# Projection order inside each attention group changed from K, V, Q to V, K, Q, with the matching PSUM bank rotation and semaphore waits

A Trainium2 kernel in raw Bass, reviewed for correctness before it was run.

## The reference

~~~python
import math
import jax, jax.numpy as jnp
from jax import lax
import numpy as np
D_MODEL = 1024
BATCH = 1
SEQ = 1024
DEPTH = 1
HEAD_DIM = 128
ATTN_GROUPS = ((128, 1), (512, 4), (2048, 16))
N_GROUPS = 3
HEADS_PER_GROUP = 4
ATTN_QKV_W = N_GROUPS * HEADS_PER_GROUP * HEAD_DIM
ATTN_OUT = HEADS_PER_GROUP * HEAD_DIM
CONV_CH = 512
CONV_WIDTH = 31
N_MEM = 256
N_XHEADS = 4
XATTN_W = N_XHEADS * HEAD_DIM
N_BRANCH = 3
D_FF = 2816
FFN_CONV_WIDTH = 3
N_BUCKETS = 32
MAX_DISTANCE = 2048
N_REL_HEADS = N_GROUPS * HEADS_PER_GROUP
RMS_EPS = 1e-6
LN_EPS = 1e-5
N_IN = 3 * ATTN_QKV_W + 2 * CONV_CH + XATTN_W + N_BRANCH * D_MODEL
IN_SPLITS = (ATTN_QKV_W, 2 * ATTN_QKV_W, 3 * ATTN_QKV_W,
             3 * ATTN_QKV_W + CONV_CH, 3 * ATTN_QKV_W + 2 * CONV_CH,
             3 * ATTN_QKV_W + 2 * CONV_CH + XATTN_W)
kernel_name = "hybrid_gated_dilated_conformer_block"
def rms_norm(x, w, eps=RMS_EPS):
    xf = x.astype(jnp.float32)
    y = xf * lax.rsqrt(jnp.mean(xf * xf, axis=-1, keepdims=True) + eps)
    return (y * w.astype(jnp.float32)).astype(x.dtype)
def layer_norm(x, w, b, eps=LN_EPS):
    xf = x.astype(jnp.float32)
    mu = jnp.mean(xf, axis=-1, keepdims=True)
    xc = xf - mu
    y = xc * lax.rsqrt(jnp.mean(xc * xc, axis=-1, keepdims=True) + eps)
    return (y * w.astype(jnp.float32) + b.astype(jnp.float32)).astype(x.dtype)
def causal_depthwise_conv(x, w, b):
    K, C = w.shape
    y = lax.conv_general_dilated(
        x, w[:, None, :].astype(x.dtype), window_strides=(1,), padding=[(K - 1, 0)],
        dimension_numbers=("NWC", "WIO", "NWC"), feature_group_count=C)
    return y + b.astype(x.dtype)
def t5_bucket(dist):
    max_exact = N_BUCKETS // 2
    d = jnp.maximum(dist.astype(jnp.float32), 1.0)
    large = max_exact + (jnp.log(d / max_exact) / math.log(MAX_DISTANCE / max_exact)
                         * (N_BUCKETS - max_exact)).astype(jnp.int32)
    large = jnp.minimum(large, N_BUCKETS - 1)
    return jnp.where(dist < max_exact, dist, large)
def dilated_window_attention(q, k, v, bias_cols, window, dilation):
    B, S, H, Dh = q.shape
    n = window // dilation
    span = n * dilation
    s_pad = -(-S // span) * span
    nb = s_pad // span
    def to_blocks(a):
        a = jnp.pad(a, ((0, 0), (0, s_pad - S), (0, 0), (0, 0)))
        a = a.reshape(B, nb * n, dilation, H, Dh).transpose(0, 2, 1, 3, 4)
        return a.reshape(B, dilation, nb, n, H, Dh)
    def with_prev(a):
        prev = jnp.pad(a, ((0, 0), (0, 0), (1, 0), (0, 0), (0, 0), (0, 0)))[:, :, :-1]
        return jnp.concatenate([prev, a], axis=3)
    qb = to_blocks(q)
    kk = with_prev(to_blocks(k))
    vv = with_prev(to_blocks(v))
    qi = jnp.arange(n)[:, None]
    kj = jnp.arange(2 * n)[None, :]
    step = qi + n - kj
    band = (step >= 0) & (step <= n)
    not_before_start = (jnp.arange(nb)[:, None, None] > 0) | (kj[None] >= n)
    mask = band[None] & not_before_start
    bucket = t5_bucket(jnp.clip(step, 0, None) * dilation)
    bias = jnp.transpose(bias_cols[bucket].astype(jnp.float32), (2, 0, 1))
    scores = jnp.einsum("brnqhd,brnkhd->brnhqk", qb, kk).astype(jnp.float32) * (Dh ** -0.5) + bias
    scores = jnp.where(mask[:, None], scores, -jnp.inf)
    m = jnp.max(scores, axis=-1, keepdims=True)
    p = jnp.exp(scores - m)
    l = jnp.sum(p, axis=-1, keepdims=True)
    o = jnp.einsum("brnhqk,brnkhd->brnqhd", p.astype(v.dtype), vv).astype(jnp.float32)
    l_t = jnp.swapaxes(l[..., 0], 3, 4)
    lse_t = jnp.swapaxes((m + jnp.log(l))[..., 0], 3, 4)
    o = o / l_t[..., None]
    def from_blocks(a):
        a = a.reshape(B, dilation, nb * n, H, -1).transpose(0, 2, 1, 3, 4)
        return a.reshape(B, s_pad, H, -1)[:, :S]
    return from_blocks(o), from_blocks(lse_t[..., None])[..., 0]
def memory_cross_attention(zq, mem, mem_norm_w, w_mem_kv, xq_norm_w, xk_norm_w):
    B, S, _ = zq.shape
    mem_n = rms_norm(mem, mem_norm_w)
    kv = mem_n @ w_mem_kv
    mk, mv = jnp.split(kv, 2, axis=-1)
    mk = rms_norm(mk.reshape(B, -1, N_XHEADS, HEAD_DIM), xk_norm_w)
    mv = mv.reshape(B, -1, N_XHEADS, HEAD_DIM)
    q = rms_norm(zq.reshape(B, S, N_XHEADS, HEAD_DIM), xq_norm_w)
    s = jnp.einsum("bshd,bmhd->bhsm", q, mk).astype(jnp.float32) * (HEAD_DIM ** -0.5)
    p = jax.nn.softmax(s, axis=-1).astype(mv.dtype)
    o = jnp.einsum("bhsm,bmhd->bshd", p, mv)
    return o.reshape(B, S, XATTN_W)
def setup_inputs(seed: int = 0) -> dict:
    key = jax.random.key(seed)
    ks = iter(jax.random.split(key, 32))
    nrm = lambda shape, scale: scale * jax.random.normal(next(ks), shape, jnp.float32)
    L = DEPTH
    return {
        "x": nrm((BATCH, SEQ, D_MODEL), 1.0),
        "mem": nrm((BATCH, N_MEM, D_MODEL), 1.0),
        "rel_bias_table": nrm((N_BUCKETS, N_REL_HEADS), 0.2),
        "attn_norm_w": 1.0 + nrm((L, D_MODEL), 0.02),
        "w_in": nrm((L, D_MODEL, N_IN), D_MODEL ** -0.5),
        "b_gate": nrm((L, N_BRANCH * D_MODEL), 0.02),
        "q_norm_w": 1.0 + nrm((L, N_GROUPS, HEAD_DIM), 0.02),
        "k_norm_w": 1.0 + nrm((L, N_GROUPS, HEAD_DIM), 0.02),
        "w_attn_o": nrm((L, ATTN_OUT, D_MODEL), ATTN_OUT ** -0.5),
        "conv_dw_w": nrm((L, CONV_WIDTH, CONV_CH), CONV_WIDTH ** -0.5),
        "conv_dw_b": nrm((L, CONV_CH), 0.02),
        "conv_ln_w": 1.0 + nrm((L, CONV_CH), 0.02),
        "conv_ln_b": nrm((L, CONV_CH), 0.02),
        "w_conv_o": nrm((L, CONV_CH, D_MODEL), CONV_CH ** -0.5),
        "mem_norm_w": 1.0 + nrm((L, D_MODEL), 0.02),
        "w_mem_kv": nrm((L, D_MODEL, 2 * XATTN_W), D_MODEL ** -0.5),
        "xq_norm_w": 1.0 + nrm((L, HEAD_DIM), 0.02),
        "xk_norm_w": 1.0 + nrm((L, HEAD_DIM), 0.02),
        "w_cross_o": nrm((L, XATTN_W, D_MODEL), XATTN_W ** -0.5),
        "w_out": nrm((L, D_MODEL, D_MODEL), D_MODEL ** -0.5),
        "ffn_norm_w": 1.0 + nrm((L, D_MODEL), 0.02),
        "w_up": nrm((L, D_MODEL, 2 * D_FF), D_MODEL ** -0.5),
        "ffn_conv_w": nrm((L, FFN_CONV_WIDTH, 2 * D_FF), FFN_CONV_WIDTH ** -0.5),
        "ffn_conv_b": nrm((L, 2 * D_FF), 0.02),
        "w_down": nrm((L, D_FF, D_MODEL), D_FF ** -0.5),
    }
def reference(x, mem, rel_bias_table, attn_norm_w, w_in, b_gate, q_norm_w, k_norm_w, w_attn_o,
              conv_dw_w, conv_dw_b, conv_ln_w, conv_ln_b, w_conv_o, mem_norm_w, w_mem_kv,
              xq_norm_w, xk_norm_w, w_cross_o, w_out, ffn_norm_w, w_up, ffn_conv_w, ffn_conv_b,
              w_down):
    B, S, _ = x.shape
    h = x
    for l in range(DEPTH):
        xn = rms_norm(h, attn_norm_w[l])
        z = xn @ w_in[l]
        zq, zk, zv, zc_val, zc_gate, zx_q, zg = jnp.split(z, IN_SPLITS, axis=-1)
        q = rms_norm(zq.reshape(B, S, N_GROUPS, HEADS_PER_GROUP, HEAD_DIM), q_norm_w[l][:, None, :])
        k = rms_norm(zk.reshape(B, S, N_GROUPS, HEADS_PER_GROUP, HEAD_DIM), k_norm_w[l][:, None, :])
        v = zv.reshape(B, S, N_GROUPS, HEADS_PER_GROUP, HEAD_DIM)
        outs, lses = [], []
        for g, (win, dil) in enumerate(ATTN_GROUPS):
            cols = rel_bias_table[:, g * HEADS_PER_GROUP:(g + 1) * HEADS_PER_GROUP]
            o_g, lse_g = dilated_window_attention(q[:, :, g], k[:, :, g], v[:, :, g], cols, win, dil)
            outs.append(o_g)
            lses.append(lse_g)
        wts = jax.nn.softmax(jnp.stack(lses), axis=0)
        attn = jnp.sum(wts[..., None] * jnp.stack(outs), axis=0).astype(x.dtype)
        y_attn = attn.reshape(B, S, ATTN_OUT) @ w_attn_o[l]
        u = zc_val * jax.nn.sigmoid(zc_gate)
        u = causal_depthwise_conv(u, conv_dw_w[l], conv_dw_b[l])
        u = jax.nn.silu(layer_norm(u, conv_ln_w[l], conv_ln_b[l]))
        y_conv = u @ w_conv_o[l]
        y_cross = memory_cross_attention(zx_q, mem, mem_norm_w[l], w_mem_kv[l],
                                         xq_norm_w[l], xk_norm_w[l]) @ w_cross_o[l]
        gates = jax.nn.sigmoid((zg + b_gate[l]).astype(jnp.float32)).astype(x.dtype)
        gates = gates.reshape(B, S, N_BRANCH, D_MODEL)
        merged = gates[:, :, 0] * y_attn + gates[:, :, 1] * y_conv + gates[:, :, 2] * y_cross
        h = h + merged @ w_out[l]
        hn = rms_norm(h, ffn_norm_w[l])
        up = causal_depthwise_conv(hn @ w_up[l], ffn_conv_w[l], ffn_conv_b[l])
        a, gt = jnp.split(up, 2, axis=-1)
        h = h + (jax.nn.silu(gt) * a) @ w_down[l]
    return h
_drawn_inputs = setup_inputs
def setup_inputs(seed=0):
    import zlib
    import numpy as np
    out = dict(_drawn_inputs(seed))
    spreads = {}
    factors = {'rel_bias_table': 4.21,
     'attn_norm_w': 6.904,
     'b_gate': 8.0,
     'q_norm_w': 8.0,
     'k_norm_w': 8.0,
     'conv_dw_b': 22.068,
     'conv_ln_w': 33.485,
     'conv_ln_b': 35.491,
     'mem_norm_w': 8.0,
     'xq_norm_w': 8.0,
     'xk_norm_w': 8.0,
     'ffn_norm_w': 15.25,
     'ffn_conv_b': 15.006}
    for name, (base, spread) in spreads.items():
        noise = np.random.default_rng([zlib.crc32(name.encode()), seed]).standard_normal(out[name].shape)
        drawn = base * np.exp(spread * noise) if base else spread * noise
        out[name] = __import__('jax').numpy.asarray(drawn.astype(out[name].dtype))
    for name, factor in factors.items():
        out[name] = (out[name] * factor).astype(out[name].dtype)
    return out
~~~

## The kernel before

This version passed the check below.

Parts that the change does not touch are left out, as marked.

~~~python
import math
from contextlib import ExitStack
import numpy as np
import concourse.bass as bass
from concourse import mybir
F32 = mybir.dt.float32
F32R = mybir.dt.float32r
ALU = mybir.AluOpType
ACT = mybir.ActivationFunctionType
AX = mybir.AxisListType
P = 128
S = 1024
D = 1024
NT = S // P
KT = D // P
CW = 512
HD = 128
NH = 4
NG = 3
DIL = (1, 4, 16)
STEPS = 128
SPACING = (1, 4, 8)
CONV_W = 31
CONV_CH = 512
FT = CONV_CH // P
N_MEM = 256
MT = N_MEM // P
D_FF = 2816
NU = D_FF // P
N_BUCKETS = 32
MAX_DISTANCE = 2048
RMS_EPS = 1e-6
LN_EPS = 1e-5
MASKED = -1e30
RING = 8
LINE = 384
V_ATTN_NORM = 0
V_MEM_NORM = V_ATTN_NORM + KT
V_FFN_NORM = V_MEM_NORM + KT
V_GATE_B = V_FFN_NORM + KT
V_QNORM = V_GATE_B + 3 * KT
V_KNORM = V_QNORM + NG
V_XQ = V_KNORM + NG
V_XK = V_XQ + 1
V_DW_B = V_XK + 1
V_LN_W = V_DW_B + FT
V_LN_B = V_LN_W + FT
ROWS_A = V_LN_B + FT
V_FB = ROWS_A
V_FW = V_FB + 2 * NU
V_DW = V_FW + 3 * 2 * NU
NV = V_DW + FT * CONV_W
assert ROWS_A + 2 * NU <= P and NV <= CW
V_QS = NV
NVECS = NV + NG + 1
SLOTS_GROUP = 3 * RING
BASE_MEM = 0
BASE_ATT = BASE_MEM + 2 * RING
BASE_GLU = BASE_ATT + NG * SLOTS_GROUP
BASE_CROSS = BASE_GLU + 2 * RING
SLOTS_BRANCH = 3 * RING
BASE_BRANCH = BASE_CROSS + RING
BASE_WOUT = BASE_BRANCH + 3 * SLOTS_BRANCH
BASE_UP = BASE_WOUT + 2 * RING
BASE_DOWN = BASE_UP
COL_Q, COL_K, COL_V = 0, NG * CW, 2 * NG * CW
COL_VAL = 3 * NG * CW
COL_GLU = COL_VAL + CONV_CH
COL_XQ = COL_GLU + CONV_CH
COL_GATE = COL_XQ + CW
def bias_constants():
    onehot = np.zeros((N_BUCKETS + 1, NG * LINE), np.float32)
    exact = N_BUCKETS // 2
    for g in range(NG):
        for i in range(LINE):
            apart = 2 * STEPS - 1 - i
            d = apart * SPACING[g]
            if d < 0 or d > STEPS * DIL[g] or d % DIL[g]:
                row = N_BUCKETS
            else:
                large = exact + int(np.float32(math.log(max(d, 1) / exact) / math.log(MAX_DISTANCE / exact)
                                               * (N_BUCKETS - exact)))
                row = d if d < exact else min(large, N_BUCKETS - 1)
            onehot[row, g * LINE + i] = 1.0
    return onehot
def build(nc, x, mem, rel_bias_table, attn_norm_w, w_in, b_gate, q_norm_w, k_norm_w, w_attn_o, conv_dw_w,
# ... lines 87 to 93 left out
    with ctx:
# ... lines 95 to 101 left out
        ACTS = 3 * RING * slot_bytes
        act_hi = at("act_hi", ACTS, [KT, S], F32R)
        act_lo = at("act_lo", ACTS + KT * S * 4, [KT, S], F32R)
        SMALL = ACTS + 2 * KT * S * 4
        ident = at("ident", SMALL, [P])
        vecs = at("vecs", SMALL + 1024, [NVECS])
        STATS = SMALL + 1024 + (NVECS * 4 + 31) // 32 * 32
# ... lines 109 to 118 left out
        FREE = (STATS + 536 + 511) // 512 * 512
        psum = ctx.enter_context(nc.psum_tensor("psum", [P, 8, CW], F32))
        def banks(b, n=2):
            return psum[:, b:b + n, :].rearrange("p b c -> p (b c)")
        bias_lines = nc.dram_tensor("bias_lines", (NG, NH, LINE), F32).ap()
        bias_rows = nc.dram_tensor("bias_rows", (NG, NH, P, LINE), F32).ap()
        group_out = [nc.dram_tensor(f"group_out{g}", (S, NH * HD + 2 * NH), F32).ap() for g in range(NG)]
        h_dram = nc.dram_tensor("h_scratch", (S, D), F32).ap()
        def sem(name):
            return ctx.enter_context(nc.semaphore(name))
# ... lines 129 to 133 left out
            if not (isinstance(turn, int) and turn == 0):
                sp.wait_ge(w_lo[pos % 2], 4 * (turn - 1) + pos // 2 + 1)
            sp.dma_start(stage[:, pos, :], src).then_inc(w_loaded[pos], 16)
        def split_hi(act, turn, pos):
            act.wait_ge(w_loaded[pos], 16 * (turn + 1))
            if not (isinstance(turn, int) and turn == 0):
                act.wait_ge(w_freed, RING * (turn - 1) + pos + 1)
            nc.scalar.copy(whi[:, pos, :], stage[:, pos, :]).then_inc(w_hi, 1)
        def split_lo(dve, turn, pos):
            dve.wait_ge(w_hi, RING * turn + pos + 1)
            nc.vector.tensor_tensor(wlo[:, pos, :], stage[:, pos, :], whi[:, pos, :].bitcast(F32),
                              ALU.subtract).then_inc(w_lo[pos % 2], 1)
        def wait_slot(pe, turn, pos):
            pe.wait_ge(w_lo[pos % 2], 4 * turn + pos // 2 + 1)
        def splits_act(act, turn, first=0, end=RING):
            for pos in range(first, end):
                split_hi(act, turn, pos)
        def splits_dve(dve, turn, first=0, end=RING):
            for pos in range(first, end):
                split_lo(dve, turn, pos)
        def piece(w, k, col):
            return w[k * P:(k + 1) * P, col:col + CW]
        sources = []
        for col in (0, CW):
            sources.append([piece(w_mem_kv, k, col) for k in range(KT)])
        for g in range(NG):
            for col in (COL_K, COL_V, COL_Q):
                sources.append([piece(w_in, k, col + g * CW) for k in range(KT)])
        for col in (COL_GLU, COL_VAL, COL_XQ):
            sources.append([piece(w_in, k, col) for k in range(KT)])
        for b, gate in enumerate((2, 1, 0)):
            pieces = []
            for j in range(2):
                pieces += [piece(w_in, k, COL_GATE + gate * D + j * CW) for k in range(KT)]
                pieces += [piece(w_branch_o[b], k, j * CW) for k in range(FT)]
            sources += [pieces[i * RING:(i + 1) * RING] for i in range(3)]
        for j in range(2):
            sources.append([piece(w_out, k, j * CW) for k in range(KT)])
        def load_turns(sp, first, last):
            for turn in range(first, last):
                for pos in range(RING):
                    load_slot(sp, turn, pos, sources[turn][pos])
        def three(pe, dst, lhs, rhs, first, last):
            nc.tensor.matmul(dst, lhs[1], rhs[0], start=first, stop=False, skip_group_check=True)
            nc.tensor.matmul(dst, lhs[0], rhs[1], start=False, stop=False, skip_group_check=True)
            return nc.tensor.matmul(dst, lhs[0], rhs[0], start=False, stop=last, skip_group_check=True)
        gemm_done = sem("gemm_done")
        gemm_freed = sem("gemm_freed")
        def in_turn_of_three(i):
            g, pos = divmod(i, 3 * NT)
            return 0 <= g < NG - 1 and pos >= 2 * NT + 4 or 0 < g < NG and pos < 4
        def third_bank(i):
            return 2 * (i - 2 * NT - 4) % 3
        def gemm_bank(index):
            i = index - 2 * MT
            if i in (3 * NT + 3, 6 * NT + 3):
                return 4
            if in_turn_of_three(i):
                return third_bank(i)
            return 3 if i in (3 * NT + 4, 6 * NT + 4) else index % 2
        def norm_bank(n):
            g, t = divmod(n - MT, 2 * NT)
            i = 3 * NT * g + t + (NT if t >= NT else 0)
            return third_bank(i + 2) if in_turn_of_three(i + 1) else 2
        def token_gemm(pe, index, turn, lhs, first, last, between=None, ks=range(KT)):
            if index >= 2 and ks[0] == 0:
                pe.wait_ge(gemm_freed, index - 1)
            for k in ks:
                if first:
                    wait_slot(pe, turn, k)
                mm = three(pe, psum[:, gemm_bank(index), :], lhs(k), (whi[:, k, :], wlo[:, k, :]), k == 0, k == KT - 1)
                if last:
                    mm.then_inc(w_freed, 1)
                elif k == KT - 1:
                    mm.then_inc(gemm_done, 1)
                if between:
                    between(k)
        def wait_gemm(eng, index):
            if index < 2 * MT:
                chunk, last = index // MT, index % MT == MT - 1
            else:
                chunk, last = 2 + (index - 2 * MT) // NT, (index - 2 * MT) % NT == NT - 1
            if chunk < BASE_GLU // RING:
                turn = chunk
            elif chunk == BASE_GLU // RING:
                turn = BASE_CROSS // RING
            else:
                turn = BASE_WOUT // RING + chunk - BASE_GLU // RING - 1
            if last:
# ... lines 223 to 246 left out
        class Rows:
            def __init__(self, before, rows, junk, tiles, batch, wcol, hi, lo, stat=0, banks=lambda b: (4, 5, 6, 7)):
                self.rows, self.junk, self.tiles, self.batch, self.wcol = rows, junk, tiles, batch, wcol
                self.hi, self.lo, self.stat, self.banks = hi, lo, stat, banks
                self.tile0 = before.tile0 + before.tiles if before else 0
                self.batch0 = before.batch0 + before.tiles // before.batch if before else 0
                self.bank0 = before.bank0 + before.tiles // before.batch * KT if before else 0
            def bank(self, b, k):
                return self.banks(b)[k % 4]
# ... lines 256 to 262 left out
        def rows_pool(pool, r, b):
# ... lines 264 to 268 left out
            nc.gpsimd.tensor_tensor(row_scale[:, s], row_meansq[:, s], minus_half[:, 0:r.batch],
                                    ALU.pow).then_inc(row_rstd, 1)
        def rows_act_scale(act, r, tiles, rstd_done):
            act.wait_ge(row_rstd, r.batch0 + rstd_done)
            for t in tiles:
                nc.scalar.activation(r.rows[:, t, :], r.rows[:, t, :], ACT.Copy,
                                     scale=row_scale[:, r.stat + t:r.stat + t + 1]).then_inc(row_scaled, 1)
        def rows_dve_scale(dve, r, b, tiles=None):
            dve.wait_ge(row_rstd, r.batch0 + b + 1)
            for t in tiles or range(b * r.batch, (b + 1) * r.batch):
                nc.vector.tensor_scalar(r.rows[:, t, :], r.rows[:, t, :], row_scale[:, r.stat + t:r.stat + t + 1],
                                        None, ALU.mult).then_inc(row_scaled, 1)
# ... lines 281 to 320 left out
        MEM_KV = [("mk_hi", [NH, N_MEM]), ("mk_lo", [NH, N_MEM]), ("mv_hi", [MT, CW]), ("mv_lo", [MT, CW])]
        new_kv = [at("new_" + name, FREE + 74752 + i * 4096, shape, F32R) for i, (name, shape) in enumerate(MEM_KV)]
        kv_dram = [nc.dram_tensor(name, [P] + shape, F32).ap() for name, shape in MEM_KV]
# ... lines 324 to 363 left out
        hn_hi = sem("hn_hi")
        hn_lo = sem("hn_lo")
        s_done = sem("s_done")
        s_read = sem("s_read")
# ... lines 368 to 373 left out
        pt_lo_done = sem("pt_lo_done")
        o_done = sem("o_done")
        o_read = sem("o_read")
        o_stored = [sem("o_stored_even"), sem("o_stored_odd")]
# ... lines 378 to 416 left out
        def norm_pe(pe, n, index, qn):
            pe.wait_ge(gemm_freed, index + 1)
            if n >= 1:
                pe.wait_ge(hn_lo, n)
            for h in range(NH):
                tr = nc.tensor.transpose(psum[:, norm_bank(n), h * HD:(h + 1) * HD], qn[:, h * HD:(h + 1) * HD], ident[:])
# ... lines 423 to 431 left out
        def norm_dve_lo(dve, n, wcol, hi, lo, r=1):
            dve.wait_ge(hn_hi, n + 1)
            src = norm_heads(n, r)
            for h in range(NH) if r > 1 else [slice(None)]:
                step = nc.vector.scalar_tensor_tensor(lo[:, h], src[:, h], vecs[:, wcol:wcol + 1], hi[:, h].bitcast(F32),
                                                      ALU.mult, ALU.subtract)
            step.then_inc(hn_lo, 1)
        def values_hi(act, n, index, hi):
            wait_gemm(act, index)
# ... lines 441 to 459 left out
        X_FIRST = 3
        def line_bank(g):
            return 7 if g == 1 else 3
        def bias_line(pe, g):
            if g == 0:
                pe.wait_ge(masked_set, 1)
                pe.wait_ge(bias_params_loaded, 16 * len(bias_param_loads))
            elif g == 2:
                pe.wait_ge(lines_copied, 1)
            nc.tensor.matmul(psum[0:NH, line_bank(g), 0:LINE], table_aug[0:N_BUCKETS + 1, g * NH:(g + 1) * NH],
                             onehot_sb[0:N_BUCKETS + 1, g * LINE:(g + 1) * LINE],
                             start=True, stop=True).then_inc(lines_mm, 1)
        def memory_stage():
            early, late = param_loads[:2], param_loads[2:]
            ON_ACT = 5
# ... lines 475 to 634 left out
        X_ROWS = FREE + 65536 + FT * (S + 32) * 4 + 2 * S * 4
# ... lines 636 to 638 left out
        W_HALF = NU // 2
        w_sums = nc.dram_tensor("w_sums", (W_HALF, 4, P, CW), F32).ap()
        T1, T3, T4, T2 = range(4)
        W_SUM_WINDOWS = {}
        W_SUM_SLOTS = {}
# ... lines 644 to 652 left out
        USES = [sum(1 for par, _ in W_SUM_SLOTS.values() if par == p) for p in range(2)]
# ... lines 654 to 663 left out
                dve.wait_ge(raw_loaded[par], 64 * w_sums_uses(n))
            for j in which:
                if j:
                    dve.wait_ge(t_sum, 4 * n + j)
                dst, a, b = ((b11, b12, b11), (b12, b22, b12), (b22, b22, b11), (b21, b21, b22))[j]
                nc.vector.tensor_tensor(dst, a, b, ALU.subtract).then_inc(t_sum, 1)
        class Tile:
            def __init__(self, kind, g, t, i):
                self.kind, self.g, self.t = kind, g, t
                self.index = 2 * MT + i
                self.turn = BASE_CROSS // RING if kind == "X" else BASE_ATT // RING + i // NT
                self.n = MT + 2 * NT * g + (NT if kind == "Q" else 0) + t
                self.v = MT + NT * g + t
                self.a = NT * g + t
                self.prev = kind == "Q" and (t > 0 if g == 0 else t % 2 == 1 if g == 1 else False)
                self.width = 2 * P if self.prev or kind == "X" else P
                self.qcol = V_QS + g
                self.lhs = act_tile(slice(t * P, (t + 1) * P)) if kind in "KX" else group_tile(g, t)
                self.last = t == NT - 1
                self.paired = kind == "Q"
                self.low_bank = 6 if kind == "Q" and g == NG - 1 else third_bank(i + 3)
                self.narrow = kind == "Q" and self.width == P
                self.sq, self.qn, self.qT, self.sc, self.pt = (
                    (x_sq, x_qn, x_qT, x_sc, x_pt) if kind == "X" else (sq, qn, qT, sc, pt))
        tiles = []
        for g in range(NG):
            for kind in "KVQ":
                tiles += [Tile(kind, g, t, len(tiles) + t) for t in range(NT)]
        tiles += [Tile("X", NG, t, len(tiles) + t) for t in range(NT)]
        N_TILES = len(tiles)
        NARROW = [tl.a for tl in tiles if tl.narrow]
        assert tiles[NT - 1].index == 2 * MT + NT - 1
        A_Q = NG * NT
        A_ALL = A_Q + NT
        GROUP_TILES = range(0, N_TILES - NT)
        CROSS_TILES = range(N_TILES - NT, N_TILES)
        def first_part(tl):
            return {"V": RING - 1, "K": RING - 2 if tl.g else RING // 2, "Q": RING // 2, "X": RING // 2}[tl.kind]
        def tile_of(part, i, kinds):
            return tiles[i] if i in part and tiles[i].kind in kinds else None
        def rows_of(tl):
            g, t = tl.g, tl.t
            if g == 0:
                return group_out[g][t * P:(t + 1) * P, :]
            if g == 1:
                return group_out[g].rearrange("(b p r) c -> r b p c", r=4, p=P)[t // 2, t % 2]
            return group_out[g].rearrange("(p r) c -> r p c", r=8)[t]
        per_tile = 2 * 16
        cmb_step = sem("cmb_step")
        def pair_bank(tl, h):
            return psum[:, tl.low_bank if h < 2 else 7, h % 2 * 2 * P:(h % 2 + 1) * 2 * P].rearrange(
                "p (z d) -> p z d", z=2)
        def pair_parts(tl):
# ... lines 717 to 733 left out
        def feature_half(pe, bank, slots, acts, f, half, first, last, done, between=None):
            for k, s in enumerate(slots):
# ... lines 736 to 742 left out
                if last:
                    mm.then_inc(w_freed, 1)
                elif half == 1 and k == len(slots) - 1:
                    mm.then_inc(done, 1)
                if between:
                    between(k)
        def wait_feature(eng, done, n):
            chunk, gate = n // 4, done is gate_done
            if n % 4 < 3:
                eng.wait_ge(done, n + 1 - chunk)
            elif chunk == 0:
                eng.wait_ge(w_freed, BASE_GLU + (1 if gate else 2) * RING)
            else:
# ... lines 756 to 775 left out
        PAD = CONV_W - 1
# ... lines 777 to 788 left out
        HEAD = 7
        REST = CONV_W - HEAD
# ... lines 791 to 793 left out
        N_CONV = len(conv_list)
# ... lines 795 to 800 left out
                dve.wait_ge(conv_done, conv_list.index((f, tap + 1)) + 1)
            if tap == CONV_W - 1:
                dve.wait_ge(pad_set, 1)
                dve.wait_ge(prod_done, f + 1)
                if f == 1:
                    dve.wait_ge(sig_done, 3)
                if f >= 2:
                    dve.wait_ge(conv_done, conv_list.index((f - 2, 0)) + 1)
                step = nc.vector.tensor_scalar(total, src, w, vecs[:, V_DW_B + f:V_DW_B + f + 1], ALU.mult, ALU.add)
            else:
                step = nc.vector.scalar_tensor_tensor(u[:, f, 0:S] if tap == 0 else total, src, w, total,
                                                      ALU.mult, ALU.add)
            step.then_inc(conv_done, 1)
        conv_steps = iter(range(N_CONV))
        def conv(dve, count):
            for _, n in zip(range(count), conv_steps):
                conv_step(dve, n)
        def tiles_pe(pe, part, filler):
            first, end = part[0], part[-1] + 1
            for i in range(first, end + 4):
                if i < end:
                    tl = tiles[i]
                    if i == NT // 2:
                        pe.wait_ge(row_lo, xr.bank0 + 2 * KT)
                    if tl.kind == "X" and tl.t == 0:
                        pe.wait_ge(sig_done, FT - 1)
                    apart = tl.kind == "K" and tl.g and tl.t == 3
                    if apart:
                        pe.wait_ge(s_read, NT * tl.g)
                    elif in_turn_of_three(i) and in_turn_of_three(i - 1):
                        pe.wait_ge(hn_lo, tiles[i - 2].n + 1)
                    if tl.kind == "K" and tl.g and tl.t == 6:
                        pe.wait_ge(o_read, 2 * NT * tl.g)
                    between = None
                    if 2 <= i <= 3:
                        pe.wait_ge(row_scaled, NT)
                        between = lambda k: None if k % 2 else rows_pe_bank(pe, xr, 1, (i - 2) * 4 + k // 2)
                    lhs = tl.lhs
                    if i == 0:
                        between = lambda k: rows_pe_bank(pe, xr, 0, k + KT - X_FIRST) if k < X_FIRST else None
                        def lhs(k):
                            pe.wait_ge(row_lo, xr.bank0 + k + 1)
                            return tiles[0].lhs(k)
                    token_gemm(pe, tl.index, tl.turn, lhs, tl.t == 0, tl.last, between)
                    if i == 0:
                        bias_line(pe, 2)
                else:
                    j = i - end
                    if j == 2:
                        pe.wait_ge(hn_lo, tiles[end - 1].n + 1)
                    if j == 3:
                        pe.wait_ge(p_done, tiles[end - 1].a + 1)
                    filler(j)
                tl = tile_of(part, i - 1, "KQX")
                if tl:
                    if tl.kind == "X" and tl.t == 0:
                        pe.wait_ge(sig_done, FT)
                    earlier = tile_of(part, i - 5, "QX")
                    if earlier and earlier.paired and in_turn_of_three(i):
                        pe.wait_ge(o_read, 2 * earlier.a + 2)
                    norm_pe(pe, tl.n, tl.index, tl.qn)
                tl = tile_of(part, i - 2, "QX")
                if tl:
                    pe.wait_ge(hn_lo, tl.n + 1)
                    if tl.kind == "Q":
                        if tl.a >= 1:
# ... lines 867 to 900 left out
                if tl:
                    pe.wait_ge(pt_lo_done, tl.a + 1)
                    if tl.kind == "X" and tl.t:
                        pe.wait_ge(b_lo, tl.t)
                    elif tl.a >= 1:
                        pe.wait_ge(o_read, 2 * tl.a)
                    for h in range(NH):
                        for j in range(tl.width // P):
# ... lines 909 to 912 left out
                                dst = pair_bank(tl, h)
                                mm = two(pe, dst, probs[0], v_both[:, :, tl.t - tl.prev + j, h * HD:(h + 1) * HD],
                                         probs[1], *ends)
                                continue
                            if tl.kind == "Q":
                                vals = [half[:, tl.t - tl.prev + j, h * HD:(h + 1) * HD] for half in vT]
                                lhs, rhs = probs, vals
                            else:
                                vals = [half[:, j, h * HD:(h + 1) * HD] for half in mv]
                                lhs, rhs = vals, probs
                            mm = three(pe, psum[:, 7, h * HD:(h + 1) * HD], lhs, rhs, *ends)
                    mm.then_inc(o_done, 1)
        def tiles_act(act, part, at_tail):
            first, end = part[0], part[-1] + 1
            for i in range(first, end + 5):
                tl = tile_of(part, i, "KVQX")
                if tl:
                    if i == 1:
                        act.wait_ge(row_scaled, NT // 2)
                        rows_act_scale(act, xr, range(NT // 2, NT), 2)
                    if 2 <= i <= 3:
                        rows_act_hi(act, xr, 1, range(4 * i - 8, 4 * i - 4))
                    cut = first_part(tl)
                    if tl.last:
                        splits_act(act, tl.turn + 1, 0, cut)
                    if tl.kind == "V":
                        if tl.t == 0 and tl.g:
                            act.wait_ge(o_done, tl.a)
                        values_hi(act, tl.v, tl.index, vT[0][:, tl.t, :])
                        if tl.last:
                            splits_act(act, tl.turn + 1, cut)
                    else:
                        norm_act_square(act, tl.n, tl.index, tl.sq)
                tl = tile_of(part, i - 1, "K")
                if tl:
                    free = (s_done, NT * tl.g) if tl.g else None
                    norm_act_hi(act, tl.n, V_KNORM + tl.g, group_cols(kT[0], tl.g, tl.t) if tl.g else
                                key_cols(kT[0], tl.t), free, (1, 4, 8)[tl.g])
                tl = tile_of(part, i - 1, "QX")
                if tl:
                    norm_act_hi(act, tl.n, tl.qcol, tl.qT[0][:], (s_done, tl.a) if tl.a else None)
                tl = tile_of(part, i, "KQX")
                if tl and tl.last:
                    splits_act(act, tl.turn + 1, first_part(tl))
                tl = tile_of(part, i - 4, "Q")
                if tl:
                    act.wait_ge(o_done, tl.a + 1)
                    if tl.a >= 2:
                        act.wait_ge(o_stored[tl.a % 2], per_tile * (tl.a // 2))
                    for b, (main, _) in enumerate(pair_parts(tl)):
                        copied = nc.scalar.copy(pair_dst(tl)[:, 2 * b:2 * b + 2, :], main)
                    copied.then_inc(o_read, 1)
                tl = tile_of(part, i - 2, "QX")
                if tl:
# ... lines 967 to 977 left out
                if tl:
                    act.wait_ge(tp_done, tl.a + 1)
                    if tl.a >= 1:
                        act.wait_ge(o_done, tl.a)
                    c = NH * tl.width
                    nc.scalar.copy(tl.pt[0][:, 0:c], banks(5)[:, 0:c]).then_inc(pt_hi_done, 1)
# ... lines 984 to 998 left out
                if tl:
                    if tl.t == 0:
                        act.wait_ge(prod_done, FT)
                    act.wait_ge(o_done, tl.a + 1)
                    nc.scalar.copy(bact_tile(0, tl.t), bank_channels(7)).then_inc(b_hi, 1)
                if i == end + 2:
                    at_tail()
        def tiles_pool(pool, part):
            for tl in (tiles[i] for i in part):
                if tl.kind != "V":
                    norm_pool(pool, tl.n)
        def tiles_dve(dve, part, free_time):
            first, end = part[0], part[-1] + 1
            for i in range(first, end + 4):
# ... lines 1013 to 1079 left out
                if tl:
                    dve.wait_ge(b_hi, tl.t + 1)
                    nc.vector.tensor_tensor(bact_tile(1, tl.t), bank_channels(7),
                                            bact_tile(0, tl.t).bitcast(F32),
                                            ALU.subtract).then_inc(b_lo, 1)
                tl = tile_of(part, i, "KVQ")
                if tl and 2 <= tl.t < 6:
                    for n in reversed(W_SUM_WINDOWS[tl.turn]) if tl.turn in W_SUM_WINDOWS else ():
# ... lines 1088 to 1094 left out
        def attention_stage():
            def sync(sp):
                def load_blocks(turn, n):
                    par, pos0 = W_SUM_SLOTS[n]
                    for j, (k, col) in enumerate(((n, 0), (n, 1), (n + W_HALF, 0), (n + W_HALF, 1))):
                        pos = pos0 + j
                        sp.wait_ge(w_lo[pos % 2], 4 * (turn - 1) + pos // 2 + 1)
                        sp.dma_start(stage[:, pos, :], piece(w_down, k, col * CW)).then_inc(raw_loaded[par], 16)
                def store_blocks(n):
                    par, pos0 = W_SUM_SLOTS[n]
# ... lines 1105 to 1107 left out
                def load_turn(turn):
# ... lines 1109 to 1117 left out
                    for n in blocks[1:] + blocks[:1]:
                        par, pos0 = W_SUM_SLOTS[n]
                        sp.wait_ge(gated_stored[par], w_sums_uses(n) * 64)
                        for pos in range(pos0, pos0 + 4):
                            load_slot(sp, turn, pos, sources[turn][pos])
                sp.wait_ge(hn_lo, MT)
                sp.wait_ge(gemm_freed, 2 * MT)
                for src, dst in zip(new_kv, kv_dram):
# ... lines 1126 to 1157 left out
        def glu_stage():
            def sync(sp):
                load_turns(sp, turn_glu + 1, turn_glu + 2)
                sp.wait_ge(o_done, A_Q)
                for src, dst in zip(kv_dram, mkT + mv):
                    sp.dma_start(dst[:].bitcast(F32), src).then_inc(kv_loaded, 16)
# ... lines 1164 to 1179 left out
            def vector(dve):
                dve.wait_ge(o_done, A_Q)
                nc.vector.memset(u[:, :, 0:PAD], 0.0).then_inc(pad_set, 1)
                splits_dve(dve, turn_glu + 1)
# ... lines 1184 to 1242 left out
        LN_STEPS = [5 + 11 * q // 2 for q in range(NT)]
# ... lines 1244 to 1313 left out
        def group_weights_dve(dve):
# ... lines 1315 to 1320 left out
            sums, neg = gstat[:, :, :, 0:NH], gstat[:, :, :, NH:]
            chained(nc.vector.tensor_tensor(c_low[:], neg[:, 0], neg[:, 1], ALU.min), 1)
            chained(nc.vector.tensor_tensor(c_low[:], c_low[:], neg[:, 2], ALU.min), 2)
            for g in range(NG):
                last = nc.vector.tensor_tensor(c_shift[:, g], c_low[:], neg[:, g], ALU.subtract)
# ... lines 1326 to 1384 left out
        PREP_STEPS = NT + 2
        SIGMOID_AFTER = (2, 5, 7)
        NOTHING = (lambda e, q: None,) * 4
# ... lines 1388 to 1401 left out
        CONV_GATES = (14, 3, 28)
        CONV_VALUES = 3
        def gate_col(gate, f):
            col = V_GATE_B + gate * KT + f
            return vecs[:, col:col + 1]
        def branch_stage(b, gate):
            first = BASE_BRANCH + b * SLOTS_BRANCH
# ... lines 1409 to 1438 left out
            def gate_sigmoid(act, f):
                n = before + f
                wait_feature(act, gate_done, n)
                if b == 0 and f < 2:
                    act.wait_ge(s_done, A_ALL)
                elif b == 0 and f < 4:
                    act.wait_ge(o_done, A_ALL)
                if b == 2 and f < 4:
                    act.wait_ge(sum_done, KT)
# ... lines 1448 to 1517 left out
        H_BATCH = 2
        HB = H_BATCH * P
# ... lines 1520 to 1525 left out
        T_DOWN = BASE_DOWN // RING
        HALF_K = KT // 2
        xt = [at(f"xt{b}", FREE + off, [KT, HB]) for b, off in enumerate((86016, 0, 8192, 16384))]
        T_BYTES = HALF_K * CW * 4
# ... lines 1530 to 1536 left out
        U_W = FREE + 32768
# ... lines 1538 to 1547 left out
        gated_dram = nc.dram_tensor("gated_scratch", (NU * P, S), F32).ap()
        BANK_A, BANK_B, BANK_E = (0, 4), (1, 5), (2, 3)
        H_LAST_BANKS = (2, 3, 6, 7)
# ... lines 1551 to 1602 left out
        H_PARTS = [(0, K1), (0, K2), (1, K1), (1, K2), (2, K2), (3, K2)]
# ... lines 1604 to 1626 left out
        T_SUMS = [(1, 0), (2, 0), (3, 0), (1, 1), (2, 1), (3, 1), (4, 1), (4, 0)]
        T_HALVES = [(2, 0), (3, 0), (1, 0), (2, 1), (3, 1), (1, 1), (4, 1), (4, 0)]
        T_LOWS = [(2, 0), (2, 1), (3, 0), (3, 1), (1, 0), (1, 1), (4, 1), (4, 0)]
        def t_dve_sum(dve, i, q):
            near, far = xt[q], xt[q + 2]
            if i == 1:
# ... lines 1633 to 1637 left out
                a, b = far[:, K1, :], near[:, K1, :]
            elif i == 2:
                if q == 0:
                    dve.wait_ge(h_raw, 3 * KT)
                dve.wait_ge(t_sum, TS0 + T_SUMS.index((1, q)) + 1)
                a, b = far[:, K2, :], t_raw(1, q)
            elif i == 3:
                a, b = far[:, K2, :], far[:, K1, :]
            else:
# ... lines 1647 to 1660 left out
        def up_param(base, kind, U):
            col = base + kind * NU + U
            return vecs[:, bass.ds(col, 1)]
        up_cols = w_up.rearrange("(k p) (h c) -> p h k c", p=P, h=2)
        def up_load(sp, U, par):
# ... lines 1666 to 1672 left out
        S_OF = {5: 0, 6: 1, 7: 2, 3: 3}
# ... lines 1674 to 1680 left out
        def up_act_hi(act, U, half_U, par, i, ahead=False):
# ... lines 1682 to 1686 left out
            if ahead:
                for n in range(1, 8):
                    act.wait_ge(up_lo[n], 1)
            elif not first:
                act.wait_ge(up_p[i], U)
            nc.scalar.copy(up_slot(i, 0, ahead), up_source(par, i)).then_inc(up_hi[i], 1)
# ... lines 1693 to 1696 left out
        def up_dve_sum(dve, U, half_U, par, s):
# ... lines 1698 to 1702 left out
            if s == 0:
                dve.wait_ge(raw_loaded[par], 32 * half_U + (32 + RAW0[par]))
                ins = nc.vector.tensor_tensor(u_sums[:, 0], value_low, up_block(par, 4), ALU.add)
            elif s == 1:
                dve.wait_ge(up_sum, 4 * U + 1)
                ins = nc.vector.tensor_tensor(u_sums[:, 1], u_sums[:, 0], up_block(par, 1), ALU.subtract)
            elif s == 2:
                ins = nc.vector.tensor_tensor(u_sums[:, 2], up_block(par, 1), value_low, ALU.subtract)
            else:
# ... lines 1712 to 1819 left out
        def w_out_stage():
# ... lines 1821 to 1874 left out
            def vector(dve):
# ... lines 1876 to 1878 left out
                def first_pairs(step):
                    if step in (2, 3):
                        for s in (0, 1) if step == 2 else (2, 3):
                            up_dve_sum(dve, 0, 0, 0, s)
                    elif step in (4, 5, 6, 7):
                        for i in ((1, 2), (6, 7), (5, 3), (4,))[step - 4]:
                            up_dve_lo(dve, 0, 0, i)
                    elif step in (NT, NT + 1):
                        up_dve_lo(dve, 1, 1, step - NT + 1, True)
                        for s in (0, 1) if step == NT else (2, 3):
# ... lines 1889 to 1912 left out
        DOWN_ORDER = (2, 1, 7, 6, 4, 5, 3)
        DOWN_STEPS = len(DOWN_ORDER) * W_HALF
        SLOTS = 4
# ... lines 1916 to 1923 left out
        GATED_TILES = list(range(W_HALF, NU)) + list(range(W_HALF))
        GATED_SLOTS = [21, 8, 9, 10, 11, 19, 20, 12, 13, 14, 15, 16, 17, 18] + list(range(8))
# ... lines 1926 to 1938 left out
        A_LOADS = [(i, j, k) for i, j in ((1, 2), (1, 1), (2, 1), (2, 2)) for k in range(W_HALF)]
# ... lines 1940 to 1942 left out
        DOWN_A = {1: (1, 1), 2: (1, 2), 4: (2, 2), 7: (1, 1), 6: (1, 1), 5: (2, 1), 3: (1, 2)}
        SUM_ORDER = (7, 6, 5, 3)
        DOWN_B = {1: (0, 0), 2: (1, 0), 3: (1, 1), 4: T4, 5: T1, 6: T2, 7: T3}
# ... lines 1946 to 1952 left out
        def a_sum(dve, step):
# ... lines 1954 to 1956 left out
            if p == 7:
                a_wait(dve, 2, 1, k)
                dve.wait_ge(gs_lo_done, DOWN_ORDER.index(1) * W_HALF + k + 1)
                a, b, op = a_block(1, 1, k), a_block(2, 1, k), ALU.subtract
            elif p == 6:
                a_wait(dve, 2, 2, k)
                dve.wait_ge(gs_lo_done, DOWN_ORDER.index(7) * W_HALF + k + 1)
                a, b, op = a_block(2, 2, k), a_block(1, 1, k), ALU.subtract
            elif p == 5:
                dve.wait_ge(t_sum, sum_count(7, k))
                a, b, op = a_block(2, 1, k), a_block(2, 2, k), ALU.add
# ... lines 1968 to 1994 left out
        FIRST_STEPS = 5
        BANKS_E, BANKS_A = (0, 1, 2, 5), (3, 4, 6, 7)
        PRODUCT = {2: (BANKS_E, True, None, 1), 1: (BANKS_A, True, None, 1), 7: (BANKS_E, True, 0, 4),
# ... lines 1998 to 2018 left out
        def up_stage():
            LAST = NU - 1
# ... lines 2021 to 2207 left out
        def down_stage():
            def sync(sp):
                def load_block(step):
# ... lines 2211 to 2214 left out
                    if p in (1, 2, 3):
                        half, col = DOWN_B[p]
                        src = piece(w_down, half * W_HALF + k, col * CW)
                    else:
                        src = w_sums[k, DOWN_B[p]]
# ... lines 2220 to 2281 left out
            RESIDUALS = (1, 4, 3, 2)
            RESIDUAL_STEPS = (9, 24, 38, 58)
            LAST_ADD = {1: 1, 3: 4, 4: 5, 2: 6}
# ... lines 2285 to 2339 left out
_INS = ["x", "mem", "rel_bias_table", "attn_norm_w", "w_in", "b_gate", "q_norm_w", "k_norm_w", "w_attn_o",
        "conv_dw_w", "conv_dw_b", "conv_ln_w", "conv_ln_b", "w_conv_o", "mem_norm_w", "w_mem_kv", "xq_norm_w",
        "xk_norm_w", "w_cross_o", "w_out", "ffn_norm_w", "w_up", "ffn_conv_w", "ffn_conv_b", "w_down"]
def kernel(**inputs):
# ... lines 2344 to 2353 left out
    for name, a in arrays.items():
        args[name] = nc.dram_tensor("in_" + name, a.shape, _mybir.dt.from_np(a.dtype), kind="ExternalInput").ap()
    result = nc.dram_tensor("out_0", (1, S, D), _mybir.dt.float32, kind="ExternalOutput").ap()
# ... lines 2357 to 2360 left out
~~~

## The change

Each dilated-attention group now projects its values first, then keys, then queries. The tiles that overlap the previous group's last softmax and value products are therefore V tiles, which need no RMS norm and no transpose bank. This removes the special use of PSUM bank 4 and shifts the waits on `s_read` and `o_read` one tile each. V tile t waits only for the earlier products that still read its slot of `vT`, rather than for the whole previous group.

~~~diff
--- before.py
+++ after.py
@@ -156,9 +156,9 @@
         sources = []
         for col in (0, CW):
             sources.append([piece(w_mem_kv, k, col) for k in range(KT)])
         for g in range(NG):
-            for col in (COL_K, COL_V, COL_Q):
+            for col in (COL_V, COL_K, COL_Q):
                 sources.append([piece(w_in, k, col + g * CW) for k in range(KT)])
         for col in (COL_GLU, COL_VAL, COL_XQ):
             sources.append([piece(w_in, k, col) for k in range(KT)])
         for b, gate in enumerate((2, 1, 0)):
@@ -185,16 +185,14 @@
         def third_bank(i):
             return 2 * (i - 2 * NT - 4) % 3
         def gemm_bank(index):
             i = index - 2 * MT
-            if i in (3 * NT + 3, 6 * NT + 3):
-                return 4
             if in_turn_of_three(i):
                 return third_bank(i)
             return 3 if i in (3 * NT + 4, 6 * NT + 4) else index % 2
         def norm_bank(n):
             g, t = divmod(n - MT, 2 * NT)
-            i = 3 * NT * g + t + (NT if t >= NT else 0)
+            i = 3 * NT * g + NT + t
             return third_bank(i + 2) if in_turn_of_three(i + 1) else 2
         def token_gemm(pe, index, turn, lhs, first, last, between=None, ks=range(KT)):
             if index >= 2 and ks[0] == 0:
                 pe.wait_ge(gemm_freed, index - 1)
@@ -686,9 +684,9 @@
                 self.sq, self.qn, self.qT, self.sc, self.pt = (
                     (x_sq, x_qn, x_qT, x_sc, x_pt) if kind == "X" else (sq, qn, qT, sc, pt))
         tiles = []
         for g in range(NG):
-            for kind in "KVQ":
+            for kind in "VKQ":
                 tiles += [Tile(kind, g, t, len(tiles) + t) for t in range(NT)]
         tiles += [Tile("X", NG, t, len(tiles) + t) for t in range(NT)]
         N_TILES = len(tiles)
         NARROW = [tl.a for tl in tiles if tl.narrow]
@@ -823,14 +821,13 @@
                     if i == NT // 2:
                         pe.wait_ge(row_lo, xr.bank0 + 2 * KT)
                     if tl.kind == "X" and tl.t == 0:
                         pe.wait_ge(sig_done, FT - 1)
-                    apart = tl.kind == "K" and tl.g and tl.t == 3
-                    if apart:
+                    if in_turn_of_three(i) and in_turn_of_three(i - 1) and tiles[i - 2].kind == "Q":
+                        pe.wait_ge(hn_lo, tiles[i - 2].n + 1)
+                    if tl.kind == "V" and tl.g and tl.t == 4:
                         pe.wait_ge(s_read, NT * tl.g)
-                    elif in_turn_of_three(i) and in_turn_of_three(i - 1):
-                        pe.wait_ge(hn_lo, tiles[i - 2].n + 1)
-                    if tl.kind == "K" and tl.g and tl.t == 6:
+                    if tl.kind == "V" and tl.g and tl.t == 5:
                         pe.wait_ge(o_read, 2 * NT * tl.g)
                     between = None
                     if 2 <= i <= 3:
                         pe.wait_ge(row_scaled, NT)
@@ -935,10 +932,10 @@
                     cut = first_part(tl)
                     if tl.last:
                         splits_act(act, tl.turn + 1, 0, cut)
                     if tl.kind == "V":
-                        if tl.t == 0 and tl.g:
-                            act.wait_ge(o_done, tl.a)
+                        if tl.g:
+                            act.wait_ge(o_done, NT * (tl.g - 1) + min(tl.t + 2, NT))
                         values_hi(act, tl.v, tl.index, vT[0][:, tl.t, :])
                         if tl.last:
                             splits_act(act, tl.turn + 1, cut)
                     else:
~~~

## The check

The check is the build for the chip, then a run in the instruction-level simulator with its race detector on. The run must end, and the outputs must be finite and agree with the reference within bounds. The ways it can end:

A. it passes
B. a data race: two accesses to the same memory (SBUF, PSUM or DRAM) that nothing orders, a PSUM bank conflict among them
C. a semaphore race: a wait that different increments can meet, or an increment or clear that is not ordered with a wait and can change what the wait sees
D. deadlock or hang: instructions wait on each other for ever, whether the build finds the cycle, the simulator stops, or the run times out
E. NaN or inf turns up in an output or on the way
F. wrong values: finite, but they differ from the reference by more than the check allows
G. a read of memory that was never written or still holds another tile's data, or an access out of bounds
H. the build refuses the kernel: no space, an operand or instruction that the hardware rules do not allow, or a check of the builder such as low-precision accumulation
I. the chip stops the program with an error

## The review, before the run

**Weights and numbering.** `sources` and `tiles` are permuted alike, so `turn = BASE_ATT // RING + i // NT` still names the right weights. K sits at positions 8–15 and Q at 16–23, which matches `i = 3 * NT * g + NT + t` in `norm_bank`. For X tiles that i is at least 80, so the bank stays 2. The counts `n`, `v` and `a` stay monotonic. Safe.

**PSUM rotation, i = 20..27 (44..51 repeats it).** At step j the GEMM uses `third_bank(j)`, norm(j-1) uses `third_bank(j+1)`, and PV(j-4) uses `third_bank(j-1)`.
- GEMM 25 writes bank 1 after norm(23); the `hn_lo` wait still applies because tile 23 is Q.
- GEMM 26 writes bank 0, last used by PV(20). PV(21) waits `o_read >= 2 * tl.a` = 10 one step earlier. Safe.
- GEMM 27 writes bank 2, last used by PV(21). PV(22) waits for 12. Safe.
- GEMM 28 writes bank 3 after `s_read >= 8`. GEMM 29 (bank 1) and GEMM 30 (bank 0) follow `o_read >= 16`. Safe.

**PV over a V GEMM bank.** PV(21), PV(22) and PV(23) write banks 2, 1 and 0, which hold V GEMMs 24, 25 and 26. `norm_pe` used to wait `gemm_freed >= index + 1` here; V tiles have no norm. `token_gemm` at j=25 waits only for 28, while GEMM 24 needs 29. Among the waits that remain are `pt_lo_done` and PV's own wait `o_read >= 2 * tl.a`. On ACT, `values_hi(i)` precedes the `pt` copy for i-3, so that half is ordered. Through `pt_lo_done`, the other half needs DVE to subtract the V low part before `pt_lo` of i-3. That order is not shown; it is likely but unproven.

**`vT` reuse across groups.** Slot t is last read by Q tile t+1. The wait `NT * (tl.g - 1) + min(tl.t + 2, NT)` covers it, and DVE follows through the hi semaphore. The latest threshold, 8, comes from PV(23) at step 27, before V tile 30. Safe, with no cycle.

**`vT` in group 0 (least trust).** V tiles used to start at i = 8. Now V0 is written at i = 0, and the `o_done` wait is skipped because `tl.g` is 0. The input rows are still live then. ACT scales row tiles 4–7 in place at i = 1, and PE transposes them at `if 2 <= i <= 3`. They are finished only when the GEMM of i = 3 ends.

Space is tight. `FREE` works out to 117760, leaving about 93 KiB of the roughly 208 KiB usable per partition that the Trainium skill's SBUF page gives. `kT` and `vT`, each as hi and lo, take 64 KiB. `new_kv` takes 16 KiB at `FREE + 74752`. The x rows need 32 KiB.

In the old order K0 reached `kT` at ACT step 1 while rows 4–7 were live, and that passed, so those rows are not in `kT`. The natural remaining home is `vT`, exactly 32 KiB, which was idle until i = 8. The diff moves no address and adds no wait in group 0.

If that is the map, rows 4–7 lie in the lo half. DVE's V0 lo write then meets ACT's in-place scaling at i = 1, with nothing ordering them. The overlap would be harmless only if the rows end right below `new_kv`, so that rows 4–7 touch only later V slots. The allocation is not shown, so this stays an inference.

**Deadlock.** The `hn_lo` wait at i = 25 needs norm(23) at step 24. The `o_read >= 16` wait at i = 29 needs PV(23) at step 27 and the copies after it. No cycle found.

**Numerics and shapes.** Operands and accumulation flags are unchanged. V for group 0 uses contiguous token tiles, so i < 4 needs only the first batch of rows.

Chances: A 33%, B 53%, C 1%, D 5%, E 1%, F 4%, G 1%, H 1%, I 1%.
Forecast: B.

## The result

The version failed with a data race.

~~~text
RaceCondition: Single-core race (core 0)
READ(x_rows_73) without proper synchronization with prior op WRITE(v_both_85) which is Activation instruction #68, but this READ is only synchronized with Activation instructions through #67.
Prior Instruction I-9932 : ACT TensorCopy wait:S[gemm_done]>=3 out=[dt.float32r@v_both_85_set:[[8192, 128], [1, 512]]] in=[dt.float32@psum_set:[[4096, 128], [1, 512]]]  update:S[v_hi_done]++1
Current Instruction I-9935 : ACT Activation wait:S[row_rstd]>=3 out=[dt.float32@x_rows_73_set+4096:[[8192, 128], [1, 1024]]] in=[dt.float32@x_rows_73_set+4096:[[8192, 128], [1, 1024]], 0, dt.float32@row_stats_64_set+24:[[30, 128], [1, 1]], 0] func=ActivationFunctionType.Copy  update:S[row_scaled]++1
~~~

## The repair

A later version passed the same check. Against the failing version:

~~~diff
--- before.py
+++ after.py
@@ -151,19 +151,19 @@
         def splits_dve(dve, turn, first=0, end=RING):
             for pos in range(first, end):
                 split_lo(dve, turn, pos)
         def piece(w, k, col):
             return w[k * P:(k + 1) * P, col:col + CW]
         sources = []
         for col in (0, CW):
             sources.append([piece(w_mem_kv, k, col) for k in range(KT)])
         for g in range(NG):
-            for col in (COL_V, COL_K, COL_Q):
+            for col in (COL_V, COL_K, COL_Q) if g else (COL_K, COL_V, COL_Q):
                 sources.append([piece(w_in, k, col + g * CW) for k in range(KT)])
         for col in (COL_GLU, COL_VAL, COL_XQ):
             sources.append([piece(w_in, k, col) for k in range(KT)])
         for b, gate in enumerate((2, 1, 0)):
             pieces = []
             for j in range(2):
                 pieces += [piece(w_in, k, COL_GATE + gate * D + j * CW) for k in range(KT)]
                 pieces += [piece(w_branch_o[b], k, j * CW) for k in range(FT)]
             sources += [pieces[i * RING:(i + 1) * RING] for i in range(3)]
@@ -185,19 +185,19 @@
         def third_bank(i):
             return 2 * (i - 2 * NT - 4) % 3
         def gemm_bank(index):
             i = index - 2 * MT
             if in_turn_of_three(i):
                 return third_bank(i)
             return 3 if i in (3 * NT + 4, 6 * NT + 4) else index % 2
         def norm_bank(n):
             g, t = divmod(n - MT, 2 * NT)
-            i = 3 * NT * g + NT + t
+            i = 3 * NT * g + t + (NT if t >= NT or g >= 1 else 0)
             return third_bank(i + 2) if in_turn_of_three(i + 1) else 2
         def token_gemm(pe, index, turn, lhs, first, last, between=None, ks=range(KT)):
             if index >= 2 and ks[0] == 0:
                 pe.wait_ge(gemm_freed, index - 1)
             for k in ks:
                 if first:
                     wait_slot(pe, turn, k)
                 mm = three(pe, psum[:, gemm_bank(index), :], lhs(k), (whi[:, k, :], wlo[:, k, :]), k == 0, k == KT - 1)
                 if last:
@@ -679,19 +679,19 @@
                 self.lhs = act_tile(slice(t * P, (t + 1) * P)) if kind in "KX" else group_tile(g, t)
                 self.last = t == NT - 1
                 self.paired = kind == "Q"
                 self.low_bank = 6 if kind == "Q" and g == NG - 1 else third_bank(i + 3)
                 self.narrow = kind == "Q" and self.width == P
                 self.sq, self.qn, self.qT, self.sc, self.pt = (
                     (x_sq, x_qn, x_qT, x_sc, x_pt) if kind == "X" else (sq, qn, qT, sc, pt))
         tiles = []
         for g in range(NG):
-            for kind in "VKQ":
+            for kind in "VKQ" if g else "KVQ":
                 tiles += [Tile(kind, g, t, len(tiles) + t) for t in range(NT)]
         tiles += [Tile("X", NG, t, len(tiles) + t) for t in range(NT)]
         N_TILES = len(tiles)
         NARROW = [tl.a for tl in tiles if tl.narrow]
         assert tiles[NT - 1].index == 2 * MT + NT - 1
         A_Q = NG * NT
         A_ALL = A_Q + NT
         GROUP_TILES = range(0, N_TILES - NT)
         CROSS_TILES = range(N_TILES - NT, N_TILES)
~~~

## Which parts matter

Each of these was run through the same check:

- only the part of the repair at lines 160 to 160 (from `for col in (COL_V, COL_K, COL_Q):`) of the failing version: failed with a data race, as before
- only the part of the repair at lines 194 to 194 (from `i = 3 * NT * g + NT + t`) of the failing version: failed with a data race, as before
- only the part of the repair at lines 688 to 688 (from `for kind in "VKQ":`) of the failing version: gave wrong values ("output 0 (1, 1024, 1024): relative error 4.107e-01 (under 2e-2 is asked for); farthest at (0, 24, 386): -368.4593505859375 for -10.199565887451172")
- the repair without its part at lines 160 to 160 (from `for col in (COL_V, COL_K, COL_Q):`) of the failing version: gave wrong values ("output 0 (1, 1024, 1024): relative error 4.107e-01 (under 2e-2 is asked for); farthest at (0, 24, 386): -368.4593505859375 for -10.199565887451172")
- the repair without its part at lines 194 to 194 (from `i = 3 * NT * g + NT + t`) of the failing version: passed the check
- the repair without its part at lines 688 to 688 (from `for kind in "VKQ":`) of the failing version: failed with a data race, as before

## Why

**The fault.** The lines at fault are `for kind in "VKQ":` with `for col in (COL_V, COL_K, COL_Q):`, both applied to group 0 as well as to groups 1 and 2. They move group 0's V tiles from i = 8..15 to i = 0..7. The memory of `v_both` overlaps that of `x_rows`, and at i = 0 half of the input rows are still unscaled.

**The write.** The prior instruction waits `gemm_done>=3`. Of the four memory GEMMs, the two that end a chunk increment `w_freed`, so two increment `gemm_done`. The third increment belongs to index 4 = `2 * MT`, which is attention tile 0, now V0. ACT issues this copy at i = 0 through `values_hi(act, tl.v, tl.index, vT[0][:, tl.t, :])`. It writes the first 512 elements of `v_both`. The `o_done` wait before it is skipped, because `tl.g` is 0.

**The read.** The current instruction reads and rewrites `x_rows` from element 4096. Rows are 1024 elements wide, so this is row tile 4. It is the first trip of `rows_act_scale(act, xr, range(NT // 2, NT), 2)`, at i == 1 on the same engine. Its `row_rstd` wait says nothing about the V0 copy, so the detector finds it synchronised only through #67, while the copy is #68.

**What is lost.** The missing wait is the smaller matter. In ACT's own order the copy comes first. V0's values therefore replace raw input that has not been scaled or transposed, and the in-place scaling then rewrites part of V slot 0. In the old order tile 0 was K. The first V tile came at i = 8, behind PE's transposes at `if 2 <= i <= 3` and its wait `pe.wait_ge(row_lo, xr.bank0 + 2 * KT)` at i = 4.

**What the repair does.** It returns group 0 to K, V, Q and keeps V, K, Q for the other groups. The runs of parts separate its three lines.

- Line 688, the tile order, removes the race. Without it the race stays. Alone it gives no race but a relative error of 4.107e-01, because group 0's K tiles are then multiplied by V weights and its V tiles by K weights.
- Line 160, the weight order, must agree with line 688. Alone it leaves the race. Leaving it out gives the same 4.107e-01.
- Line 194, in `norm_bank`, has nothing to do with it: the repair without it passed. The arithmetic agrees. For g = 0 and t < NT, neither i = t nor i = NT + t makes `in_turn_of_three(i + 1)` true, so both forms give bank 2. Everywhere else they give the same i.

This is a cure, since V data now arrives after the rows are finished with.

**Why a wait would not do.** Ordering ACT's scaling after V0's copy would at most silence this message, since the rows are already overwritten (not run). Nor can V0's copy wait on `row_lo` for both batches. In ACT's code the copy at i = 0 stands before the scaling at i = 1. The copy would be the waiter, and the later scaling on the same engine would have to run before `row_lo` could rise, so ACT would hang (not run).

**Not settled.** The addresses are left out. The message requires only that `v_both` begins between elements 3585 and 5119 of `x_rows`. How many later V tiles also fall on live rows, and what else shares the memory of row tiles 0–3, is not shown. What the failing version would compute with the detector off was not run.

## On a chip

Yes, it would do harm: in ACT's program order V0's copy comes before the scaling of row tile 4, and the Trainium skill's tensor-engine page calls ScalarE's queue strict FIFO, so raw input is overwritten before it is scaled and part of V slot 0 is rewritten by the scaling. This rests on the code order and on the overlap in the tool's message; no chip run is shown.

## The review in hindsight

The forecast was right and the review named the right place: group 0's V tiles arriving while row tiles 4–7 are live. The deciding step was to ask what moving V0 from i = 8 to i = 0 does to storage that had been idle until then, and to note that "the `o_done` wait is skipped because `tl.g` is 0". Ruling out `kT` for rows 4–7 agrees with the message, though K0's write at step 1 covers only tile 0's part of `kT`.

The details were off. "If that is the map, rows 4–7 lie in the lo half" assumes that all eight row tiles sit inside `vT`. The message puts `v_both`'s first slot on row tile 4, so the collision reported is V0's hi copy by ACT, not DVE's lo write. The same argument that cleared rows 4–7 of `kT` said nothing about rows 0–3, so a buffer lying only partly in `vT` was open too.

The review also treated the fault as an ordering gap. `tiles_act` as printed puts `values_hi` at i = 0 before `rows_act_scale` at i = 1, so under any map with V0's hi slot on those rows the input is lost even in order.

The point left "likely but unproven", PV products over a V GEMM bank, is code the repair keeps, and that version passed.

## What to carry to other kernels

When stages are reordered, list every buffer whose first write moves earlier and check what else lives at its addresses then; storage that was idle until the old position may be lent to another tensor. Check the first group or trip on its own, since guards such as `if tl.g:` drop their waits there and start-up work may still be in flight. If a write now precedes the last use of what it overlaps, making the reader wait for that write cannot save the data; the write must move behind that use or to other memory. A tile order and the list of weights that feeds it must change together, as the runs that changed the tile order without the weight list showed.
